# Differential-attention probabilities of a prompt chunk: combining the two softmax halves while they are turned on the tensor engine

A Trainium2 kernel in raw Bass, reviewed for correctness before it was run.

## The reference

~~~python
import math
import jax, jax.numpy as jnp
from jax import lax
import numpy as np
D_MODEL = 1024
BATCH = 1
SEQ = 1024
DEPTH = 1
DEC_BATCH = 8
DEC_SEQ = 4
PAST_LEN = 1024
PAGE_SIZE = 128
ATT_HEADS = 8
ATT_HEAD_DIM = 64
ATT_QK_W = ATT_HEADS * 2 * ATT_HEAD_DIM
ATT_V_W = ATT_HEADS * 2 * ATT_HEAD_DIM
Q_BLOCK = 128
S5_CH = 16
S5_WIDTH = D_MODEL
S5_GROUPS = S5_WIDTH // S5_CH
S5_STATE = 64
IN_COLS = 2 * ATT_QK_W + ATT_V_W + S5_WIDTH + 2 * D_MODEL
IN_SPLITS = (ATT_QK_W,
             2 * ATT_QK_W,
             2 * ATT_QK_W + ATT_V_W,
             2 * ATT_QK_W + ATT_V_W + S5_WIDTH,
             2 * ATT_QK_W + ATT_V_W + S5_WIDTH + D_MODEL)
PEER_HEADS = 8
PEER_KEY_DIM = 256
PEER_N_KEYS = 128
PEER_N_EXPERTS = PEER_N_KEYS * PEER_N_KEYS
PEER_TOPK = 16
PEER_BLOCK = 128
RMS_EPS = 1e-6
kernel_name = "hybrid_diffattn_s5_peer_step"
def rms_norm(x, g):
    xf = x.astype(jnp.float32)
    y = xf * lax.rsqrt(jnp.mean(xf * xf, axis=-1, keepdims=True) + RMS_EPS)
    return (y * g.astype(jnp.float32)).astype(x.dtype)
def lambda_init(layer):
    return 0.8 - 0.6 * math.exp(-0.3 * layer)
def diff_attention(q, k, v, q_pos, k_pos, lam):
    q1, q2 = q[..., :ATT_HEAD_DIM], q[..., ATT_HEAD_DIM:]
    k1, k2 = k[..., :ATT_HEAD_DIM], k[..., ATT_HEAD_DIM:]
    scale = ATT_HEAD_DIM ** -0.5
    mask = k_pos[None, :] <= q_pos[:, None]
    def probs(qa, ka):
        s = jnp.einsum('bqhd,bkhd->bhqk', qa, ka).astype(jnp.float32) * scale
        s = jnp.where(mask, s, -jnp.inf)
        return jax.nn.softmax(s, axis=-1)
    p = probs(q1, k1) - lam * probs(q2, k2)
    return jnp.einsum('bhqk,bkhe->bqhe', p.astype(v.dtype), v)
def prompt_attention(q, k, v, lam):
    B, S = q.shape[:2]
    nb = S // Q_BLOCK
    qb = jnp.moveaxis(q.reshape(B, nb, Q_BLOCK, ATT_HEADS, 2 * ATT_HEAD_DIM), 1, 0)
    k_pos = jnp.arange(S)
    def one(args):
        i, qi = args
        q_pos = i * Q_BLOCK + jnp.arange(Q_BLOCK)
        return diff_attention(qi, k, v, q_pos, k_pos, lam)
    ob = lax.map(one, (jnp.arange(nb), qb))
    return jnp.moveaxis(ob, 0, 1).reshape(B, S, ATT_HEADS, 2 * ATT_HEAD_DIM)
def sample_attention(q, k_new, v_new, k_past, v_past, lam):
    past = k_past.shape[1]
    n_new = q.shape[1]
    k = jnp.concatenate([k_past, k_new], axis=1)
    v = jnp.concatenate([v_past, v_new], axis=1)
    q_pos = past + jnp.arange(n_new)
    k_pos = jnp.arange(past + n_new)
    return diff_attention(q, k, v, q_pos, k_pos, lam)
def s5_scan(u, h0_re, h0_im, a_re, a_im, log_step, b_re, b_im, c_re, c_im, d_skip):
    f32 = jnp.float32
    Bsz, L, _ = u.shape
    ug = u.reshape(Bsz, L, S5_GROUPS, S5_CH).astype(f32)
    a_re, a_im = a_re.astype(f32), a_im.astype(f32)
    dt = jnp.exp(log_step.astype(f32))[:, None]
    mag = jnp.exp(a_re * dt)
    ang = a_im * dt
    lb_re, lb_im = mag * jnp.cos(ang), mag * jnp.sin(ang)
    num_re, num_im = lb_re - 1.0, lb_im
    den = a_re * a_re + a_im * a_im
    f_re = (num_re * a_re + num_im * a_im) / den
    f_im = (num_im * a_re - num_re * a_im) / den
    b_re, b_im = b_re.astype(f32), b_im.astype(f32)
    bb_re = f_re[..., None] * b_re - f_im[..., None] * b_im
    bb_im = f_re[..., None] * b_im + f_im[..., None] * b_re
    bu_re = jnp.einsum('blgc,gpc->blgp', ug, bb_re)
    bu_im = jnp.einsum('blgc,gpc->blgp', ug, bb_im)
    h0_re, h0_im = h0_re.astype(f32), h0_im.astype(f32)
    bu_re = bu_re.at[:, 0].add(lb_re * h0_re - lb_im * h0_im)
    bu_im = bu_im.at[:, 0].add(lb_re * h0_im + lb_im * h0_re)
    ar = jnp.broadcast_to(lb_re, (1, L, S5_GROUPS, S5_STATE))
    ai = jnp.broadcast_to(lb_im, (1, L, S5_GROUPS, S5_STATE))
    def combine(e1, e2):
        a1r, a1i, b1r, b1i = e1
        a2r, a2i, b2r, b2i = e2
        return (a2r * a1r - a2i * a1i,
                a2r * a1i + a2i * a1r,
                a2r * b1r - a2i * b1i + b2r,
                a2r * b1i + a2i * b1r + b2i)
    _, _, hr, hi = lax.associative_scan(combine, (ar, ai, bu_re, bu_im), axis=1)
    y = (jnp.einsum('blgp,gcp->blgc', hr, c_re.astype(f32))
         - jnp.einsum('blgp,gcp->blgc', hi, c_im.astype(f32))
         + d_skip.astype(f32) * ug)
    return y.reshape(Bsz, L, S5_WIDTH).astype(u.dtype), hr[:, -1], hi[:, -1]
def peer_ffn(h, w_query, sub_keys, expert_u, expert_v):
    B, L, D = h.shape
    T = B * L
    n_blk = -(-T // PEER_BLOCK)
    pad = n_blk * PEER_BLOCK - T
    hf = jnp.pad(h.reshape(T, D), ((0, pad), (0, 0))).reshape(n_blk, PEER_BLOCK, D)
    half = PEER_KEY_DIM // 2
    def one(xb):
        q = (xb @ w_query).reshape(PEER_BLOCK, PEER_HEADS, PEER_KEY_DIM)
        s1 = jnp.einsum('thd,hkd->thk', q[..., :half], sub_keys[:, 0]).astype(jnp.float32)
        s2 = jnp.einsum('thd,hkd->thk', q[..., half:], sub_keys[:, 1]).astype(jnp.float32)
        v1, i1 = lax.top_k(s1, PEER_TOPK)
        v2, i2 = lax.top_k(s2, PEER_TOPK)
        cand = (v1[..., :, None] + v2[..., None, :]).reshape(PEER_BLOCK, PEER_HEADS, PEER_TOPK * PEER_TOPK)
        cidx = (i1[..., :, None] * PEER_N_KEYS + i2[..., None, :]).reshape(PEER_BLOCK, PEER_HEADS, PEER_TOPK * PEER_TOPK)
        sv, si = lax.top_k(cand, PEER_TOPK)
        eidx = jnp.take_along_axis(cidx, si, axis=-1)
        gate = jax.nn.softmax(sv, axis=-1)
        u_rows = expert_u[eidx]
        act = jax.nn.gelu(jnp.einsum('thkd,td->thk', u_rows, xb), approximate=False)
        w = (gate * act.astype(jnp.float32)).astype(xb.dtype)
        return jnp.einsum('thk,thkd->td', w, expert_v[eidx])
    out = lax.map(one, hf).reshape(n_blk * PEER_BLOCK, D)[:T]
    return out.reshape(B, L, D)
def trunk_layer(x, attend, h0_re, h0_im, lw, lam_init):
    B, L = x.shape[:2]
    h = rms_norm(x, lw['norm_mix_g'])
    proj = h @ lw['w_in']
    q, k, v, u, g_att, g_s5 = jnp.split(proj, IN_SPLITS, axis=-1)
    hs = (B, L, ATT_HEADS, 2 * ATT_HEAD_DIM)
    q, k, v = q.reshape(hs), k.reshape(hs), v.reshape(hs)
    att = attend(q, k, v)
    att = (rms_norm(att, lw['subln_g']) * (1.0 - lam_init)).reshape(B, L, ATT_V_W)
    s5y, hT_re, hT_im = s5_scan(u, h0_re, h0_im, lw['s5_a_re'], lw['s5_a_im'], lw['s5_log_step'],
                                lw['s5_b_re'], lw['s5_b_im'], lw['s5_c_re'], lw['s5_c_im'], lw['s5_d'])
    z = jax.nn.gelu(s5y, approximate=False)
    s5o = z * jax.nn.sigmoid(z @ lw['w_glu'] + lw['b_glu'])
    merged = (jax.nn.sigmoid(g_att) * (att @ lw['w_proj_att'])
              + jax.nn.sigmoid(g_s5) * (s5o @ lw['w_proj_s5']))
    x = x + merged @ lw['w_out']
    x = x + peer_ffn(rms_norm(x, lw['norm_ffn_g']), lw['peer_w_query'], lw['peer_sub_keys'],
                     lw['peer_u'], lw['peer_v'])
    return x, k, v, hT_re, hT_im
def setup_inputs(seed: int = 0) -> dict:
    key = jax.random.key(seed)
    ks = iter(jax.random.split(key, 40))
    f32 = jnp.float32
    def nrm(shape, scale):
        return jax.random.normal(next(ks), shape, f32) * scale
    HD2 = 2 * ATT_HEAD_DIM
    n_pages = PAST_LEN // PAGE_SIZE
    n_used = DEC_BATCH * n_pages
    n_phys = n_used + (n_used + 3) // 4
    perm = jax.random.permutation(next(ks), n_phys)
    page_table = perm[:n_used].reshape(DEC_BATCH, n_pages).astype(jnp.int32)
    G, P, C = S5_GROUPS, S5_STATE, S5_CH
    return {
        'x_prompt': nrm((BATCH, SEQ, D_MODEL), 1.0),
        'x_sample': nrm((DEC_BATCH, DEC_SEQ, D_MODEL), 1.0),
        'cache_k': nrm((DEPTH, n_phys, PAGE_SIZE, ATT_HEADS, HD2), 1.0),
        'cache_v': nrm((DEPTH, n_phys, PAGE_SIZE, ATT_HEADS, HD2), 1.0),
        'state_s5_re': nrm((DEPTH, DEC_BATCH, G, P), 0.3),
        'state_s5_im': nrm((DEPTH, DEC_BATCH, G, P), 0.3),
        'page_table': page_table,
        'norm_mix_g': 1.0 + nrm((DEPTH, D_MODEL), 0.02),
        'w_in': nrm((DEPTH, D_MODEL, IN_COLS), D_MODEL ** -0.5),
        'lambda_q1': nrm((DEPTH, ATT_HEAD_DIM), 0.1),
        'lambda_k1': nrm((DEPTH, ATT_HEAD_DIM), 0.1),
        'lambda_q2': nrm((DEPTH, ATT_HEAD_DIM), 0.1),
        'lambda_k2': nrm((DEPTH, ATT_HEAD_DIM), 0.1),
        'subln_g': 1.0 + nrm((DEPTH, HD2), 0.02),
        's5_a_re': -0.5 + nrm((DEPTH, G, P), 0.01),
        's5_a_im': jnp.pi * jnp.arange(P, dtype=f32) + nrm((DEPTH, G, P), 0.01),
        's5_log_step': jax.random.uniform(next(ks), (DEPTH, G), f32, math.log(1e-3), math.log(1e-1)),
        's5_b_re': nrm((DEPTH, G, P, C), C ** -0.5),
        's5_b_im': nrm((DEPTH, G, P, C), C ** -0.5),
        's5_c_re': nrm((DEPTH, G, C, P), P ** -0.5),
        's5_c_im': nrm((DEPTH, G, C, P), P ** -0.5),
        's5_d': nrm((DEPTH, G, C), 1.0),
        'w_glu': nrm((DEPTH, S5_WIDTH, S5_WIDTH), S5_WIDTH ** -0.5),
        'b_glu': nrm((DEPTH, S5_WIDTH), 0.02),
        'w_proj_att': nrm((DEPTH, ATT_V_W, D_MODEL), ATT_V_W ** -0.5),
        'w_proj_s5': nrm((DEPTH, S5_WIDTH, D_MODEL), S5_WIDTH ** -0.5),
        'w_out': nrm((DEPTH, D_MODEL, D_MODEL), D_MODEL ** -0.5),
        'norm_ffn_g': 1.0 + nrm((DEPTH, D_MODEL), 0.02),
        'peer_w_query': nrm((DEPTH, D_MODEL, PEER_HEADS * PEER_KEY_DIM), D_MODEL ** -0.5),
        'peer_sub_keys': nrm((DEPTH, PEER_HEADS, 2, PEER_N_KEYS, PEER_KEY_DIM // 2), (PEER_KEY_DIM // 2) ** -0.5),
        'peer_u': nrm((DEPTH, PEER_N_EXPERTS, D_MODEL), D_MODEL ** -0.5),
        'peer_v': nrm((DEPTH, PEER_N_EXPERTS, D_MODEL), PEER_HEADS ** -0.5),
        'norm_final_g': 1.0 + nrm((D_MODEL,), 0.02),
    }
def reference(x_prompt, x_sample, cache_k, cache_v, state_s5_re, state_s5_im, page_table,
              norm_mix_g, w_in, lambda_q1, lambda_k1, lambda_q2, lambda_k2, subln_g,
              s5_a_re, s5_a_im, s5_log_step, s5_b_re, s5_b_im, s5_c_re, s5_c_im, s5_d,
              w_glu, b_glu, w_proj_att, w_proj_s5, w_out,
              norm_ffn_g, peer_w_query, peer_sub_keys, peer_u, peer_v, norm_final_g):
    f32 = jnp.float32
    xp, xs = x_prompt, x_sample
    n_seq, n_pages = page_table.shape
    kp, vp, srp, sip, ksm, vsm, srs, sis = [], [], [], [], [], [], [], []
    for l in range(DEPTH):
        lam_init = lambda_init(l)
        lam = (jnp.exp(jnp.sum(lambda_q1[l].astype(f32) * lambda_k1[l].astype(f32)))
               - jnp.exp(jnp.sum(lambda_q2[l].astype(f32) * lambda_k2[l].astype(f32)))
               + lam_init)
        lw = {
            'norm_mix_g': norm_mix_g[l], 'w_in': w_in[l], 'subln_g': subln_g[l],
            's5_a_re': s5_a_re[l], 's5_a_im': s5_a_im[l], 's5_log_step': s5_log_step[l],
            's5_b_re': s5_b_re[l], 's5_b_im': s5_b_im[l], 's5_c_re': s5_c_re[l], 's5_c_im': s5_c_im[l],
            's5_d': s5_d[l], 'w_glu': w_glu[l], 'b_glu': b_glu[l],
            'w_proj_att': w_proj_att[l], 'w_proj_s5': w_proj_s5[l], 'w_out': w_out[l],
            'norm_ffn_g': norm_ffn_g[l], 'peer_w_query': peer_w_query[l],
            'peer_sub_keys': peer_sub_keys[l], 'peer_u': peer_u[l], 'peer_v': peer_v[l],
        }
        h0 = jnp.zeros((xp.shape[0], S5_GROUPS, S5_STATE), f32)
        xp, k_p, v_p, hr_p, hi_p = trunk_layer(
            xp, lambda q, k, v: prompt_attention(q, k, v, lam), h0, h0, lw, lam_init)
        k_past = cache_k[l][page_table].reshape(n_seq, n_pages * PAGE_SIZE, ATT_HEADS, 2 * ATT_HEAD_DIM)
        v_past = cache_v[l][page_table].reshape(n_seq, n_pages * PAGE_SIZE, ATT_HEADS, 2 * ATT_HEAD_DIM)
        xs, k_s, v_s, hr_s, hi_s = trunk_layer(
            xs, lambda q, k, v: sample_attention(q, k, v, k_past, v_past, lam),
            state_s5_re[l], state_s5_im[l], lw, lam_init)
        kp.append(k_p); vp.append(v_p); srp.append(hr_p); sip.append(hi_p)
        ksm.append(k_s); vsm.append(v_s); srs.append(hr_s); sis.append(hi_s)
    y_prompt = rms_norm(xp, norm_final_g)
    y_sample = rms_norm(xs, norm_final_g)
    return (y_prompt, y_sample,
            jnp.stack(kp), jnp.stack(vp), jnp.stack(srp), jnp.stack(sip),
            jnp.stack(ksm), jnp.stack(vsm), jnp.stack(srs), jnp.stack(sis))
_drawn_inputs = setup_inputs
def setup_inputs(seed=0):
    import zlib
    import numpy as np
    out = dict(_drawn_inputs(seed))
    spreads = {}
    factors = {'lambda_q1': 3.188,
     'lambda_k1': 7.491,
     'subln_g': 3.288,
     's5_a_re': 15.081,
     'b_glu': 36.666,
     'norm_final_g': 7.503,
     'lambda_k2': 4.144,
     'norm_ffn_g': 3.607}
    for name, (base, spread) in spreads.items():
        noise = np.random.default_rng([zlib.crc32(name.encode()), seed]).standard_normal(out[name].shape)
        drawn = base * np.exp(spread * noise) if base else spread * noise
        out[name] = __import__('jax').numpy.asarray(drawn.astype(out[name].dtype))
    for name, factor in factors.items():
        out[name] = (out[name] * factor).astype(out[name].dtype)
    return out
~~~

## The kernel before

This version passed the check below.

Parts that the change does not touch are left out, as marked.

~~~python
from contextlib import ExitStack
import math
from collections import namedtuple
import numpy as np
import concourse.bass as bass
from concourse import mybir
F32 = mybir.dt.float32
U32 = mybir.dt.uint32
I32 = mybir.dt.int32
ALU = mybir.AluOpType
ACT = mybir.ActivationFunctionType
AX = mybir.AxisListType
P = 128
D = 1024
KC = D // P
SEQ = 1024
NSEQ, NNEW = 8, 4
NS = NSEQ * NNEW
T = SEQ + NS
TT = SEQ // P
NC3 = 3
CW = T // NC3
H = 8
HD = 64
G, PS5, CH = 64, 64, 16
GP = G // 2
ST8 = 8
NCH = SEQ // ST8
PAGES = 8
PH, PK, TOPK = 8, 128, 16
NE = PK * PK
EPS = 1e-6
LAM_INIT = 0.8 - 0.6 * math.exp(-0.3 * 0)
NEG = -1e30
LOWEST = -3e38
ARENA = 52992
ROUND = 1.5 * 2 ** 23
TWO_PI = (6.28125, 0.00193500518798828125, 2 * math.pi - 6.28125 - 0.00193500518798828125)
SIN_AT = 12
T_QK, T_GS, T_GLU, T_GA, T_QUERY = 0, 16, 32, 40, 56
def hybrid_step(nc, dr, out):
    root = ExitStack()
    with root:
        def sem(name):
            return root.enter_context(nc.semaphore(name))
        def sbuf(stack, name, shape, dt=F32):
            return stack.enter_context(nc.sbuf_tensor(name, shape, dt))
        ps = root.enter_context(nc.psum_tensor("ps", [P, 8, 512], F32))
# ... lines 49 to 66 left out
        NUG = P + NSEQ
# ... lines 68 to 82 left out
        NORM_GROUPS = ((0, 4), (4, TT + 1))
        SQ_DVE = (3, 7)
        TAKEN_ACT = (5, TT)
# ... lines 86 to 90 left out
        with nc.Block() as block:
            @block.sync
            def _(sp):
                for t in range(TT + 1):
                    sp.dma_start(xt[0:x_rows(t), t, :], dr["x"][t * P:t * P + x_rows(t), :]).then_inc(x_in[t], 16)
                    if t == 1:
                        sp.dma_start(ident[:, :], dr["ident"]).then_inc(ident_in, 16)
                        sp.dma_start(g_mix[:, :], dr["g_mix"]).then_inc(ident_in, 16)
                sp.dma_start(g_ffn[:, :], dr["g_ffn"]).then_inc(const_in, 16)
# ... lines 100 to 148 left out
            def _(dve):
# ... lines 150 to 166 left out
                for n, (a, b) in enumerate(NORM_GROUPS):
# ... lines 168 to 178 left out
                    for t in range(a, b):
                        nc.vector.tensor_scalar(factors[:, t, :], ident[:, :], ss[:, t:t + 1], None, ALU.mult).then_inc(f_done, 1)
                for t in range(2, TT + 1):
                    if t not in TAKEN_ACT:
# ... lines 183 to 212 left out
        SUP = 8
        NSUP = NCH // SUP
# ... lines 215 to 217 left out
        scr_h = nc.dram_tensor("scr_h", (P, KC * T), F32, kind="Internal").ap()
        par_in = sem("par_in")
        u_ready, u_free = sem("u_ready"), sem("u_free")
        U_PARTS = ((0, 4), (4, 6), (6, 7), (7, KC))
        u_out, ug_in = [sem(f"u_out{k}") for k in range(2)], [sem(f"ug_in{k}") for k in range(len(U_PARTS))]
        par_a, par_v, spill = sem("par_a"), sem("par_v"), sem("spill")
        scr_u = nc.dram_tensor("scr_u", (D, ST8, P), F32, kind="Internal").ap()
        scr_us = nc.dram_tensor("scr_us", (D, NNEW, NSEQ), F32, kind="Internal").ap()
        k_ready, k_free, k_d, cl_ready = sem("k_ready"), sem("k_free"), sem("k_d"), sem("cl_ready")
        toe_zero, toe_in, low_zero, ug_zero = sem("toe_zero"), sem("toe_in"), sem("low_zero"), sem("ug_zero")
        W_U = T // 3
        N_U = W_U // ST8
# ... lines 230 to 406 left out
        BG, BL = GP // 2, GP // 4
# ... lines 408 to 411 left out
        N_LOCAL = 3 * (GP // BG) * (SUP - 1)
        N_CARRIED = N_LOCAL + 1 + 4 * (NSUP - 1)
        LATE_GROUPS = ((0, BL // 2), (BL // 2, BL), (BL, 2 * BL), (2 * BL, 3 * BL), (3 * BL, GP))
        N_LATE = N_CARRIED + 4 * len(LATE_GROUPS)
# ... lines 416 to 431 left out
        scr_z = nc.dram_tensor("scr_z", (P, KC * T), F32, kind="Internal").ap()
        z_all = scr_z.rearrange("p (c t) -> p c t", c=KC)
        NYS = G // 16
# ... lines 435 to 578 left out
        NB = TT + 1
        CHUNKS = ((0, 2), (2, 5), (5, NB))
        DENSE = (4, 5)
        GATHERED = (0, 1, 2, 3, TT, 6, 7)
        SPOS = GATHERED.index(TT)
        Stage = namedtuple("Stage", "sp pe act dve pool")
        STAGES = ("glu", "s5", "v", "att", "dec", "ga", "out", "query")
        PAIR_PLAN = ((0, 0, 0, 0, 0, 0, 0, 4),
                     (7, 14, 9, 27, 0, 14, 7, 18),
                     (8, 15, 10, 28, 40, 15, 8, 16))
        PAIRS_BEFORE = [0]
        for plan in PAIR_PLAN:
            PAIRS_BEFORE.append(PAIRS_BEFORE[-1] + sum(plan))
        PAIRS_FRONT = PAIRS_BEFORE[-1]
        ROWS_AT = [PAIRS_BEFORE[c] + sum(PAIR_PLAN[c][:-1]) for c in range(len(CHUNKS))]
        h_all = scr_h.rearrange("p (c t) -> p c t", c=KC)
        NWB = 3
        TILES = (8, 16, 0, 16, 0, 16, 0, 16)
        FIRST_TILE = (T_GLU, T_GS, None, T_QK, None, T_GA, None, T_QUERY)
        PER_CHUNK = sum(TILES)
        N_TILES = len(CHUNKS) * PER_CHUNK
        GATES_AHEAD = [0, 2] + [j for k in range(2, KC) for j in (2 * k - 3, 2 * k)] + [2 * KC - 3, 2 * KC - 1]
# ... lines 601 to 647 left out
        AT_FREE = 27268
        causal_first = lay(AT_FREE + 3 * D + 2944, [P])
        with nc.Block() as block:
# ... lines 651 to 673 left out
            def _(pe):
# ... lines 675 to 685 left out
                for q in range(KC):
                    if q >= 2:
                        pe.wait_ge(yp_free, 2 * (q - 1))
                    pe.wait_ge(rec, N_CARRIED + 4 * (1 + [lo <= 4 * q < hi for lo, hi in LATE_GROUPS].index(True)))
                    for j in range(4):
                        gp = 4 * q + j
# ... lines 692 to 764 left out
        SJ = 8
        scr_k = nc.dram_tensor("scr_k", (H, P, T), F32, kind="Internal").ap()
        scr_x1 = nc.dram_tensor("scr_x1", (T, D), F32, kind="Internal").ap()
        scr_s = nc.dram_tensor("scr_s", (NB, P, 2 * PH * PK), F32, kind="Internal").ap()
        scr_t = nc.dram_tensor("scr_t", (2, P, KC, P), F32, kind="Internal").ap()
        scr_w = nc.dram_tensor("scr_w", (P // SJ, P, 2 * P, SJ), F32, kind="Internal").ap()
        scr_o = nc.dram_tensor("scr_o", (NS, D), F32, kind="Internal").ap()
        A = 27268
# ... lines 773 to 776 left out
        RING, AHEAD = 8, 6
        HEADS_AT = [0]
        for b in GATHERED:
            HEADS_AT.append(HEADS_AT[-1] + (PH if b < TT else 2))
        HEADS = HEADS_AT[-1]
        SLOTS = HEADS * TOPK
        PAIRS = SLOTS // 2
        HALF = TOPK // 2
        LAST = PAIRS + 5
# ... lines 786 to 790 left out
        AT_FAR = A - 4 * TOPK * TOPK
# ... lines 792 to 810 left out
        DEC_FIRST = PAIRS_BEFORE[2] + sum(PAIR_PLAN[2][:STAGES.index("dec")])
        DENSE_STEP = (166, 167, 174, 175, 182, 183, 190, 191, 230, 231, 238, 239, 247, 247, 247, 247)
        IN_FRONT, BESIDE_GRID = 2 * PH - 4, (13, 15, 17, 19)
# ... lines 814 to 845 left out
        KEPT = CHUNKS[-1][0]
        kept = lay(0, [PH, TT - KEPT, 2 * PK])
        EARLY = 4
# ... lines 849 to 918 left out
        TAG = 1024.0
# ... lines 920 to 958 left out
        def nearest(n, found):
            return nc.vector.tensor_reduce(found, far[:, 0:n], AX.X, ALU.min, apply_absolute_value=True)
        def sort_head(dve, g, part):
            mine, i = scores_in[:, g % 4], head_block(g)
# ... lines 963 to 977 left out
        CHOICE = {0: (0, 0), 1: (0, 1), 2: (0, 2), 4: (1, 0), 5: (1, 1), 6: (1, 2), 9: None}
# ... lines 979 to 1098 left out
        def act_step(act, p):
# ... lines 1100 to 1106 left out
            if p < PAIRS:
# ... lines 1108 to 1121 left out
                if on_pe(p):
                    m, pattern = (NS, spread) if head_block(g) == SPOS else (P, ident[:, :])
                    act.wait_ge(wgt_d, p + 1)
                    for q in range(2):
# ... lines 1126 to 1147 left out
        def pe_step(pe, p):
            if not (0 < p <= PAIRS and on_pe(p - 1)):
                return
            for s in (2 * p - 2, 2 * p - 1):
# ... lines 1152 to 1159 left out
                for c in range(2):
                    last = nc.tensor.matmul(ps[0:m, 6 + c, :], diag[:, n % 4, 0:m],
                                            ring[s % RING][:, D + 512 * c:D + 512 * (c + 1)],
                                            start=start, stop=stop, skip_group_check=True)
                last.then_inc(v_pe, 1)
        done_pairs = {"pool": -2, "dve": -2, "act": -2, "pe": -2}
# ... lines 1166 to 1188 left out
        FIRST_PAIRS = (-2, -2, -2, -2, -1, -1, -1, 0, 0, 0, 1, 1, 2, 2, 3, 4)
        FIRST_GATES = (-2, -2, -2, -2, -2, -2, -2, -1, -1, 0, 1, 1, 2, 2, 3, 4)
# ... lines 1191 to 1200 left out
        def sem_again(name):
            return spent.pop() if spent else sem(name)
        ex, pT = lay(0, [2, 2, SEQ]), lay(4096, [SEQ // P, P])
        vslot, ko = lay(5120, [2, TT + 1, P]), lay(7424, [2, 4, P])
        def att_small(at):
# ... lines 1206 to 1208 left out
        AT_SMALL = (AT_FREE + 3 * D, 21504, 21504)
        qs, ks = lay(25600, [H, NS]), lay(25856, [H, NS])
        kslot, qslot = att_small(AT_SMALL[-1])[0:2]
        names = ("ko_ready", "ko_free", "s_ready", "m_ready", "e_ready", "l_ready", "p_ready",
                 "t_ready", "t_free", "o_ready", "o_free", "ss_ready", "rt_ready", "on_ready", "oT_ready", "oT_free",
                 "qs_ready", "part")
        (ko_ready, ko_free, s_ready, m_ready, e_ready, l_ready, p_ready, t_ready, t_free,
         o_ready, o_free, ss_ready, rt_ready, on_ready, oT_ready, oT_free, qs_ready, part) = (sem(n) for n in names)
        side_gate, side_merged = sem("side_gate"), sem("side_merged")
# ... lines 1218 to 1249 left out
        def stage_merge(c, stage, fold):
# ... lines 1251 to 1279 left out
            def on_pe(pe):
                pe.wait_ge(hz_in, 16 + 128 * c)
                if fold:
                    pe.wait_ge(e_ready, 2 * units)
                    pe.wait_ge(oT_free, (c + 1) * H)
                if ends_sample:
                    pe.wait_ge(kt_free, 2 * N_PAGES)
                    pe.wait_ge(on_free, NSEQ)
                for n, j in enumerate(GATES_AHEAD if ends_sample else range(2 * KC)):
# ... lines 1289 to 1296 left out
                    if ends_sample and j == 1:
                        pe.wait_ge(n_v, 5)
                        for h in range(H):
                            last = nc.tensor.transpose(ps[:, 4, h * NS:(h + 1) * NS], osm[0:NS, h, :], ident[0:NS, 0:NS])
                        last.then_inc(n_pe, 1)
                        pe.wait_ge(n_a, 2)
# ... lines 1303 to 1375 left out
                        elif k:
                            pe.wait_ge(fv, fv0 - 1 + n % 4 // 2)
                        else:
                            pe.wait_ge(fa, fa0 - 1 + n % 4 // 2)
                        for kc in range(KC):
                            last = nc.tensor.matmul(ps[0:rows, n % 4, :], hT[:, kc, (b - b0) * P:(b - b0) * P + rows],
                                                    v_slab[:, k, kc, :], start=(kc == 0), stop=(kc == KC - 1))
                        last.then_inc(v_ready, 1)
                    peer_pe(pe, share(c, "v", b - b0, b1 - b0))
            def on_act(act):
                for b in range(b0, b1):
                    rows, tok = block_rows(b)
                    peer_act(act, share(c, "v", b - b0, b1 - b0))
                    if b >= 2:
                        act.wait_ge(v_out[b % 2], 16 * (b // 2))
                    for k in range(2):
                        act.wait_ge(v_ready, 2 * b + k + 1)
                        nc.scalar.activation(vst[0:rows, b % 2, 512 * k:512 * (k + 1)], ps[0:rows, (2 * b + k) % 4, :],
                                             ACT.Copy).then_inc(v_free, 1)
            def on_dve(dve):
                peer_dve(dve, share(c, "v", 0, 1))
            def on_pool(pool):
                peer_pool(pool, share(c, "v", 0, 1))
            return Stage(on_sp, on_pe, on_act, on_dve, on_pool)
        def stage_attention(c):
            lo, hi = chunk_cols(c)
            b0, b1 = CHUNKS[c]
            W, m0, fa0, fv0, u0, h0_ = hi - lo, first_tile(c, "att"), n_fa, n_fv, n_units, c * H
            nf = min(b1, TT) - b0
            sampled = b1 == NB
            hT, attT = lay(AT_H, [KC, W]), lay(AT_S5O, [KC, W])
            stores = 2 if sampled else 1
            N, early = H * nf, nf > 2
            kslot, qslot, causal, nmax, coef, ssq, junk_a, osb, lsum, rsum = att_small(AT_SMALL[c])
            zT, mT = lay(AT_Z0, [KC, W]), lay(AT_MT, [KC, W])
            def kq_tile(h, k):
                return m0 + 2 * h + 1 - k if c else first_kq(h, k)
            def side_of(e):
                return (e, None) if e < KC else (KC + (e - KC) // 2, (e - KC) % 2)
            def turned(n):
                h = (n - 2) // nf - 1
                return h if (n - 2) % nf == 0 and 0 <= h < H else None
            def rooted(n):
                h = (n - 1) // nf - 1
                return h if (n - 1) % nf == 0 and 0 <= h < H else None
            LATE, all_pairs = 3, share(c, "att", N - 1, N)
            def beside_unit(n):
                if c == 0:
                    return all_pairs
                return min(share(c, "att", n + 1, N), all_pairs - LATE) if n + 1 < N else all_pairs - LATE + 1
            ko_before, hist_before, k_before = 16 * c * (H // 2), max(0, c - 1) * (H // 2), c * (H // 2)
            def on_sp(sp):
                def head_in(h):
                    if c:
                        sp.dma_start(kslot[:, h % 2, 0:lo], scr_k[h, :, 0:lo]).then_inc(hist_in[h % 2], 16)
                    sp.dma_start(vslot[:, h % 2, 0:b0 + nf, :],
                                 out["v"][0:(b0 + nf) * P, h * P:(h + 1) * P].rearrange("(t p) n -> p t n", p=P)
                                 ).then_inc(vh_in[h % 2], 16)
                def k_rows_out(h):
                    sp.wait_ge(ko_free, h0_ + h + 1)
                    sp.dma_start(out["k"][lo:lo + nf * P, h * P:(h + 1) * P].rearrange("(t p) n -> p t n", p=P),
                                 ko[:, h % 2, 0:nf, :]).then_inc(ko_out[h % 2], 16)
                    if sampled:
                        sp.dma_start(out["k"][SEQ:T, h * P:(h + 1) * P], ko[0:NS, h % 2, nf, :]).then_inc(ko_out[h % 2], 16)
                    else:
                        sp.dma_start(scr_k[h, :, lo:hi], kslot[:, h % 2, lo:hi]).then_inc(k_out[h % 2], 16)
                for b in range(b1 - 2, b1):
# ... lines 1443 to 1468 left out
                for h in range(H if c else 0):
                    for j in (2 * h + 2, 2 * h + 3):
                        load_tile(sp, m0 + j - 2 + NWB)
                    if h + 1 < H:
                        if h:
                            sp.wait_ge(o_ready, u0 + h * nf)
                            if not sampled:
                                sp.wait_ge(k_out[(h - 1) % 2], 16 * (k_before + (h - 1) // 2 + 1))
                            head_in(h + 1)
                        k_rows_out(h + 1)
            def on_pe(pe):
# ... lines 1480 to 1498 left out
                def k_by_token(h):
                    pe.wait_ge(fa, fa0 + h + 1)
                    for t in range(nf):
                        last = nc.tensor.transpose(ps[:, 7, t * P:(t + 1) * P], kslot[:, h % 2, lo + t * P:lo + (t + 1) * P],
                                                   ident[:, :])
                    if sampled:
                        last = nc.tensor.transpose(ps[0:NS, 7, nf * P:(nf + 1) * P], kslot[:, h % 2, SEQ:T], ident[:, :])
                    last.then_inc(ko_ready, 1)
                def scores(h, i):
                    u, at = u0 + h * nf + i, b0 + i
                    if i == 0:
                        pe.wait_ge(fa, fa0 + h + 1)
                        if c:
                            pe.wait_ge(hist_in[h % 2], 16 * (hist_before + h // 2 + 1))
                    if u > u0:
                        pe.wait_ge(e_ready, 2 * u)
                    for n in range(at // 4 + 1):
                        w = min(512, (at + 1) * P - 512 * n)
                        for b in range(2):
                            half = slice(64 * b, 64 * b + 64)
                            nc.tensor.matmul(ps[:, 2 * b + n, 0:w], qslot[half, h % 2, i * P:(i + 1) * P],
                                             kslot[half, h % 2, 512 * n:512 * n + w], start=True, stop=True)
                    for b in range(2):
                        last = nc.tensor.matmul(ps[:, 2 * b + at // 4, at % 4 * P:(at % 4 + 1) * P], ident[:, :], causal,
                                                start=False, stop=True, skip_group_check=True)
                    last.then_inc(s_ready, 1)
                def turn_outputs(h):
                    pe.wait_ge(on_ready, h0_ + h + 1)
                    for t in range(nf):
                        last = nc.tensor.transpose(ps[:, 6, t * P:(t + 1) * P], osb[:, h % 2, t, :], ident[:, :])
                    last.then_inc(oT_ready, 1)
                def unit(n):
                    h, i = n // nf, n % nf
                    u, at, more = u0 + n, b0 + i, h + 1 < H
                    crossing = i == nf - 1
                    if n + 1 < N and (early or not crossing):
                        scores((n + 1) // nf, (n + 1) % nf)
                    if c == 0:
                        side_tile(3 * h + i)
                    pe.wait_ge(p_ready, u + 1)
                    if n:
                        pe.wait_ge(t_free, u)
                    for j in range(at + 1):
                        last = nc.tensor.transpose(ps[:, 4 + j // 4, (j % 4) * P:(j % 4 + 1) * P],
                                                   ex[:, u % 2, 0, j * P:(j + 1) * P], ident[:, :])
                    last.then_inc(t_ready, 1)
                    if n:
                        pe.wait_ge(o_free, u)
                    if turned(n) is not None:
                        turn_outputs(turned(n))
                    if more and i == 0:
                        k_tile(h + 1)
                    if more and i == 1:
                        q_tile(h + 1)
                    pe.wait_ge(t_free, u + 1)
                    if i == 0:
                        pe.wait_ge(vh_in[h % 2], 16 * (k_before + h // 2 + 1))
                    if turned(n) is not None:
                        pe.wait_ge(oT_free, h0_ + turned(n) + 1)
                    for j in range(at + 1):
                        last = nc.tensor.matmul(ps[:, 6, 0:P], pT[:, j, :], vslot[:, h % 2, j, :],
                                                start=(j == 0), stop=(j == at))
                    last.then_inc(o_ready, 1)
                    peer_pe(pe, beside_unit(n))
                    if more and crossing:
                        k_by_token(h + 1)
                        if not early:
                            scores(h + 1, 0)
                    if c == 0 and crossing:
                        side_tile(3 * h + 2)
                if c == 0:
                    pe.wait_ge(hz_in, 16)
                else:
                    pe.wait_ge(v_free, 2 * b1)
                pe.wait_ge(at_in, 16 * (c + 1))
                k_tile(0)
                q_tile(0)
                k_by_token(0)
# ... lines 1577 to 1585 left out
            def on_act(act):
                def k_in(h):
                    act.wait_ge(acc_ready, kq_tile(h, 1) + 1)
                    if h >= 2 and not sampled:
                        act.wait_ge(k_out[h % 2], 16 * (k_before + h // 2))
                    nc.scalar.activation(kslot[:, h % 2, lo:hi], ps[:, 7, 0:W], ACT.Copy).then_inc(fv, 1)
# ... lines 1592 to 1594 left out
                def k_rows(h):
# ... lines 1596 to 1598 left out
                    last = nc.scalar.activation(ko[:, h % 2, 0:nf, :].rearrange("p t n -> p (t n)"), ps[:, 7, 0:nf * P], ACT.Copy)
                    if sampled:
                        last = nc.scalar.activation(ko[0:NS, h % 2, nf, :], ps[0:NS, 7, nf * P:(nf + 1) * P], ACT.Copy)
                    last.then_inc(ko_free, 1)
                def exps(h, i):
                    u, w = u0 + h * nf + i, (b0 + i + 1) * P
                    for b in range(2):
                        act.wait_ge(m_ready, 2 * u + b + 1)
                        nc.scalar.activation(ex[:, u % 2, b, 0:w], ps[:, 2 * b:2 * b + 2, :].rearrange("p a n -> p (a n)")[:, 0:w],
                                             ACT.Exp, bias=nmax[:, u % 2, b:b + 1],
                                             accum_out=lsum[:, u % 4, b:b + 1]).then_inc(e_ready, 1)
                def output_in(h, i):
                    u = u0 + h * nf + i
# ... lines 1612 to 1638 left out
                def unit(n):
# ... lines 1640 to 1647 left out
                    if turned(n) is not None:
                        outputs(turned(n))
                    if n + 1 < N and (early or not crossing):
                        exps((n + 1) // nf, (n + 1) % nf)
                    if n:
# ... lines 1653 to 1664 left out
                    if more and crossing:
                        k_rows(h + 1)
                        if not early:
                            exps(h + 1, 0)
                if c:
# ... lines 1670 to 1675 left out
                for n in range(N):
                    unit(n)
                output_in(H - 1, nf - 1)
                squares(H - 1, nf - 1)
                for n in range(N, N + 3):
                    if turned(n) is not None:
                        outputs(turned(n))
                    if rooted(n) is not None:
                        peer_act(act, max(all_pairs - 1, -2))
                        roots(rooted(n))
                peer_act(act, all_pairs)
            def on_dve(dve):
                def samples_in(h):
                    dve.wait_ge(fa, fa0 + h + 1)
                    dve.wait_ge(fv, fv0 + h + 1)
                    nc.vector.tensor_copy(qs[:, h, :], qslot[:, h % 2, nf * P:W])
                    nc.vector.tensor_copy(ks[:, h, :], kslot[:, h % 2, SEQ:T]).then_inc(qs_ready, 1)
                def maxima(h, i):
                    u, w = u0 + h * nf + i, (b0 + i + 1) * P
                    dve.wait_ge(s_ready, u + 1)
                    for b in range(2):
                        nc.vector.tensor_reduce(nmax[:, u % 2, b:b + 1],
                                                ps[:, 2 * b:2 * b + 2, :].rearrange("p a n -> p (a n)")[:, 0:w],
                                                AX.X, ALU.max, negate=True).then_inc(m_ready, 1)
                def probabilities(h, i):
                    u, w = u0 + h * nf + i, (b0 + i + 1) * P
                    dve.wait_ge(e_ready, 2 * u + 2)
                    nc.vector.reciprocal(rsum[:, u % 4, :], lsum[:, u % 4, :]).then_inc(l_ready, 1)
                    dve.wait_ge(l_ready, 2 * u + 1)
                    nc.vector.scalar_tensor_tensor(coef[:, u % 2, :], lsum[:, u % 4, 0:1], neg_lam[:, 1:2], rsum[:, u % 4, 1:2],
                                                   ALU.mult, ALU.mult).then_inc(l_ready, 1)
                    dve.wait_ge(l_ready, 2 * u + 2)
                    e0, e1 = ex[:, u % 2, 0, 0:w], ex[:, u % 2, 1, 0:w]
                    nc.vector.scalar_tensor_tensor(e0, e1, coef[:, u % 2, 0:1], e0, ALU.mult, ALU.add).then_inc(p_ready, 1)
                def means(h):
                    dve.wait_ge(part, u0 + (h + 1) * nf)
                    s2 = (1.0 - LAM_INIT) ** 2
                    nc.vector.tensor_scalar(ssq[:, h % 2, 0:nf], ssq[:, h % 2, 0:nf], 1 / (P * s2), EPS / s2, ALU.mult, ALU.add
                                            ).then_inc(ss_ready, 1)
                def normalised(h):
                    n, r = 2 * (h0_ + h), ssq[:, h % 2, 0:nf]
                    dve.wait_ge(rt_ready, n + 1)
                    nc.vector.reciprocal(r, r).then_inc(rt_ready, 1)
                    dve.wait_ge(rt_ready, n + 2)
                    nc.vector.tensor_tensor(osb[:, h % 2, 0:nf, :], osb[:, h % 2, 0:nf, :], r.unsqueeze(2).broadcast_to([P, nf, P]),
                                            ALU.mult).then_inc(on_ready, 1)
                def side_product(e):
                    g, half = side_of(e)
                    if half == 0:
                        return
                    dve.wait_ge(side_gate, g + 1)
                    if half is None:
                        nc.vector.tensor_tensor(side_s5[:, g, :], zT[:, g, :], side_g[:, g % 2, :], ALU.mult).then_inc(gl_used, 1)
                    else:
                        dve.wait_ge(acc_ready, first_side(e) + 1)
                        nc.vector.tensor_tensor(mT[:, g - KC, :], ps[:, (1, 3, 5)[e % 3], 0:W], side_g[:, g % 2, :],
                                                ALU.mult).then_inc(side_merged, 1)
                def unit(n):
                    h, i = n // nf, n % nf
                    more, crossing = h + 1 < H, i == nf - 1
                    probabilities(h, i)
                    begin_pair(dve, beside_unit(n))
                    if n + 1 < N and (early or not crossing):
                        maxima((n + 1) // nf, (n + 1) % nf)
                    if c == 0 and i == 0 and h:
                        side_product(3 * h - 2)
                        side_product(3 * h - 1)
# ... lines 1743 to 1747 left out
                    if more and crossing:
                        if sampled:
                            samples_in(h + 1)
                        if not early:
                            maxima(h + 1, 0)
                    if c == 0 and crossing:
                        side_product(3 * h)
                peer_dve(dve, share(c, "att", 0, N))
                if sampled:
                    samples_in(0)
                maxima(0, 0)
# ... lines 1759 to 1772 left out
        NK = SEQ + NS
        ROWS = 2 * H * NNEW
        NKB, NVB = 3, 4
# ... lines 1776 to 1784 left out
        N_PAGES = NSEQ * PAGES
        N_STEPS = N_PAGES + 12
        LAST_SEQ = N_PAGES - PAGES
        KEY_HOME = {LAST_SEQ: 1, LAST_SEQ + 1: 2, LAST_SEQ + 2: 0, N_PAGES - 1: 1}
# ... lines 1789 to 1812 left out
        def stage_sample(c):
# ... lines 1814 to 1851 left out
            def on_pe(pe):
                def page_scores(n):
# ... lines 1854 to 1857 left out
                    for h in range(H):
                        last = nc.tensor.matmul(flat_s[:, p * P:(p + 1) * P], qpad[:, h * ROWS:(h + 1) * ROWS],
                                                kT[:, n % 2, h, :], start=(h == 0), stop=(h == H - 1), skip_group_check=True)
                    last.then_inc(page_used, 1)
                def probabilities_back(s):
# ... lines 1863 to 1865 left out
                    for p in range(PAGES + 1):
                        w = P if p < PAGES else NS
                        last = nc.tensor.matmul(ps[0:w, 7, p * NS:(p + 1) * NS], es[0:ROWS, p * P:p * P + w], pick[0:ROWS, :],
                                                start=True, stop=True, skip_group_check=True)
                    last.then_inc(ptn_ready, 1)
                def page_outputs(m):
# ... lines 1872 to 1876 left out
                    for h in range(H):
                        last = nc.tensor.matmul(out_rows(h), pTs[0:P, p, NNEW * h:NNEW * (h + 1)], home[:, h * P:(h + 1) * P],
                                                start=(p == 0), stop=False, skip_group_check=True)
                    last.then_inc(v_used, 1)
                    if p == PAGES - 1:
                        for h in range(H):
                            last = nc.tensor.matmul(out_rows(h), pTs[0:NS, PAGES, NNEW * h:NNEW * (h + 1)],
                                                    v_new[0:NS, h * P:(h + 1) * P], start=False, stop=True, skip_group_check=True)
                        last.then_inc(on_acc, 1)
                pe.wait_ge(e_ready, 2 * units)
                pe.wait_ge(oT_free, H * len(CHUNKS))
                for n in range(N_STEPS):
# ... lines 1889 to 1891 left out
                    if n < N_PAGES:
                        pe.wait_ge(kp_in[n % NKB], 16 * (n // NKB + 1))
                        for t in (2 * n, 2 * n + 1):
                            if t >= 3:
                                pe.wait_ge(kt_free, t - 2)
                            for j in range(4):
                                h = 4 * (t % 2) + j
                                last = nc.tensor.transpose(ps[:, t % 3, j * P:(j + 1) * P], kpg[:, n % NKB, h * P:(h + 1) * P],
                                                           ident[:, :])
                            last.then_inc(kt_ready, 1)
                    if p == 1 and 0 < s <= NSEQ:
# ... lines 1903 to 1910 left out
                    if n < N_PAGES and p == PAGES - 1:
                        page_scores(n)
                        for h in range(H):
                            last = nc.tensor.matmul(flat_s[:, SEQ:NK], qpad[:, h * ROWS:(h + 1) * ROWS], ks[:, h, :],
                                                    start=(h == 0), stop=(h == H - 1), skip_group_check=True)
                        last.then_inc(sn_ready, 1)
                    peer_pe(pe, share(c, "dec", n + 4, n_all))
# ... lines 1918 to 1943 left out
            def on_dve(dve):
# ... lines 1945 to 1960 left out
                for n in range(N_STEPS):
# ... lines 1962 to 1989 left out
                    if n < N_PAGES and p == PAGES - 1:
# ... lines 1991 to 1993 left out
                        dve.wait_ge(sn_masked, s + 1)
                        nc.vector.tensor_reduce(nm_s[0:ROWS, :], flat_s[:, 0:NK], AX.X, ALU.max, negate=True).then_inc(mn_ready, 1)
            def on_pool(pool):
                peer_pool(pool, share(c, "dec", N_STEPS + 3, n_all))
# ... lines 1998 to 2000 left out
        ht_out = sem_again("ht_out")
        attended = [at_in, ko_ready, ko_free, s_ready, m_ready, e_ready, l_ready, p_ready, t_ready, t_free, o_ready, o_free, ss_ready,
                    rt_ready, on_ready, oT_ready, oT_free, qs_ready, part, *hist_in, *vh_in,
                    dc_in, pg_in, q_zero, qp_ready, kt_ready, kt_free, page_used, sn_ready, v_used, sn_masked, mn_ready, en_ready,
# ... lines 2005 to 2009 left out
        def stage_out(c):
            lo, hi = chunk_cols(c)
            b0, b1 = CHUNKS[c]
            W = hi - lo
# ... lines 2014 to 2044 left out
            def on_pe(pe):
                def turn(b):
# ... lines 2047 to 2050 left out
                    for i in range(KC):
                        last = nc.tensor.transpose(ps[:, 4 + i // 4, (i % 4) * P:(i % 4) * P + rows],
                                                   hn[b % 2][0:rows, i * P:(i + 1) * P], ident[0:rows, 0:rows])
                    last.then_inc(g_xT, 1)
                pe.wait_ge(vs_in, 64 * c + 32)
# ... lines 2056 to 2116 left out
        def stage_queries(c):
# ... lines 2118 to 2120 left out
            nf = min(b1, TT) - b0
            sampled = b1 == NB
            h2T = lay(AT_H2T, [KC, W])
            out_before = 16 * c * (PH // 2)
            def on_sp(sp):
# ... lines 2126 to 2129 left out
                def scores_out(h):
                    sp.wait_ge(s_copied, h0_ + h + 1)
                    cols = slice(2 * PK * h, 2 * PK * (h + 1))
                    if sampled:
                        sp.dma_start(scr_s[TT, 0:NS, cols], stage_n[0:NS, h % 2, :]).then_inc(s_out[h % 2], 16)
                    else:
# ... lines 2136 to 2148 left out
            def on_pe(pe):
                def head_scores(h, k):
# ... lines 2151 to 2159 left out
                    for t in range(b1 - b0):
                        rows = P if t < nf else NS
                        last = nc.tensor.matmul(ps[0:rows, at + t // 2, (t % 2) * 2 * PK + k * PK:(t % 2) * 2 * PK + (k + 1) * PK],
                                                qT[:, j % 2, t * P:t * P + rows], key, start=True, stop=True)
                    last.then_inc(s_acc, 1)
                pe.wait_ge(g_hT, b1)
# ... lines 2166 to 2174 left out
            def on_act(act):
                def copy_out(h):
# ... lines 2177 to 2179 left out
                    if h >= 2:
                        act.wait_ge(s_out[h % 2], out_before + 16 * (h // 2))
                    rows = kept[:, h] if sampled else stage_s[:, h % 2, 0:nf]
                    if c == 0 and h < EARLY:
                        nc.scalar.activation(kept_first[:, h], flat[:, 0:2 * PK], ACT.Copy)
                    last = nc.scalar.activation(rows.rearrange("p t n -> p (t n)"), flat[:, 0:nf * 2 * PK], ACT.Copy)
                    if sampled:
                        last = nc.scalar.activation(stage_n[0:NS, h % 2, :], flat[0:NS, nf * 2 * PK:(nf + 1) * 2 * PK], ACT.Copy)
                    last.then_inc(s_copied, 1)
# ... lines 2189 to 2204 left out
        n_fa, n_fv, n_units = n_fa + H, n_fv + H, n_units + H * (CHUNKS[0][1] - CHUNKS[0][0])
        with nc.Block(no_gpsimd_drain=True) as block:
            block.sync(first_attention.sp)
            block.tensor(first_attention.pe)
# ... lines 2209 to 2212 left out
        for c in range(len(CHUNKS)):
            if c:
                stages.append(stage_glu(c))
                n_fa += KC
                stages.append(stage_merge(c, "s5", False))
                n_fa, n_fv = n_fa + KC, n_fv + KC
                stages.append(stage_values(c))
# ... lines 2220 to 2249 left out
        NE_T, GROUP, NUR, NV, NG, NW, LAG = P, 4, 4, 4, 3, 4, 2
        NQ = 2 * P // GROUP
        h2d = lay(6656, [KC, 2 * P])
        u_rows, v_rows = lay(8704, [NUR, D]), lay(8704 + NUR * D, [NV, D])
        AT_CH = 8704 + (NUR + NV) * D
        chunk, u_turned = lay(AT_CH, [2, 2 * P, SJ]), lay(AT_CH + 4096, [2, KC, P])
        STORED = 8
        fresh = [lay(8704 + 4 * D * k, [P // SJ, STORED * GROUP, SJ]) for k in range(2)]
        dense_y, dense_junk = lay(AT_CH, [2, D]), lay(AT_CH + 4096, [2, D])
        AT_G = AT_CH + 6144
# ... lines 2260 to 2264 left out
        NH = len(hots)
# ... lines 2266 to 2273 left out
        WITH_GRID = end_pair(SPOS) + 2
# ... lines 2275 to 2281 left out
        with nc.Block() as block:
# ... lines 2283 to 2330 left out
            def _(pe):
                def turn_choice(j):
                    pe.wait_ge(gate2_d, j + 1)
                    for k in range(2):
                        nc.tensor.transpose(ps[:, j, k * P:(k + 1) * P], dense_e[j][:, k, :], ident[:, :])
                    nc.tensor.transpose(ps[:, j, 2 * P:3 * P], dense_tops[j], ident[:, :]).then_inc(t3_ready, 1)
                def turn_rows(e):
                    pe.wait_ge(ur_in[e % NUR], 16 * (e // NUR + 1))
# ... lines 2339 to 2513 left out
def _layouts(a):
# ... lines 2515 to 2566 left out
    d["spread"] = np.tile(np.eye(32, dtype=np.float32), (4, 1))
    d["iota16"] = np.broadcast_to(np.arange(16, dtype=np.float32), (128, 16))
    return {k: f(v) for k, v in d.items()}
_OUTS = {
    "y": (1056, 1024), "k": (1056, 1024), "v": (1056, 1024), "s5_prompt": (128, 64), "s5_sample": (128, 512),
}
def kernel(**inputs):
# ... lines 2574 to 2577 left out
    dr = {n: nc.dram_tensor("in_" + n, a.shape, mybir.dt.from_np(a.dtype), kind="ExternalInput").ap()
          for n, a in arrays.items()}
    out = {n: nc.dram_tensor("out_" + n, s, F32, kind="ExternalOutput").ap() for n, s in _OUTS.items()}
# ... lines 2581 to 2596 left out
~~~

## The change

The change takes the full-width combination `e0 + coef * e1` off the vector engine for the prompt chunk that has three blocks and no sample rows. The vector engine now builds only a 128×128 diagonal matrix of the coefficients, kept in an unused tail of `ex`. The tensor engine turns `e0` against the identity and then adds `e1` turned against that diagonal into the same PSUM columns. The first half no longer waits for `p_ready`, the vector work per unit shrinks and the tensor engine waits less.

~~~diff
--- before.py
+++ after.py
@@ -1405,8 +1405,10 @@
             sampled = b1 == NB
             hT, attT = lay(AT_H, [KC, W]), lay(AT_S5O, [KC, W])
             stores = 2 if sampled else 1
             N, early = H * nf, nf > 2
+            joined = early and not sampled
+            coef_diag = [ex[:, k, 1, (b0 + nf) * P:(b0 + nf + 1) * P] for k in range(2)] if joined else None
             kslot, qslot, causal, nmax, coef, ssq, junk_a, osb, lsum, rsum = att_small(AT_SMALL[c])
             zT, mT = lay(AT_Z0, [KC, W]), lay(AT_MT, [KC, W])
             def kq_tile(h, k):
                 return m0 + 2 * h + 1 - k if c else first_kq(h, k)
@@ -1534,14 +1536,25 @@
                     if n + 1 < N and (early or not crossing):
                         scores((n + 1) // nf, (n + 1) % nf)
                     if c == 0:
                         side_tile(3 * h + i)
-                    pe.wait_ge(p_ready, u + 1)
+                    if not joined:
+                        pe.wait_ge(p_ready, u + 1)
                     if n:
                         pe.wait_ge(t_free, u)
+                    if joined:
+                        pe.wait_ge(e_ready, 2 * u + 1)
+                        for j in range(at + 1):
+                            nc.tensor.matmul(ps[:, 4 + j // 4, (j % 4) * P:(j % 4 + 1) * P], ex[:, u % 2, 0, j * P:(j + 1) * P],
+                                             ident[:, :], start=True, stop=False, skip_group_check=True)
+                        pe.wait_ge(p_ready, u + 1)
                     for j in range(at + 1):
-                        last = nc.tensor.transpose(ps[:, 4 + j // 4, (j % 4) * P:(j % 4 + 1) * P],
-                                                   ex[:, u % 2, 0, j * P:(j + 1) * P], ident[:, :])
+                        if joined:
+                            last = nc.tensor.matmul(ps[:, 4 + j // 4, (j % 4) * P:(j % 4 + 1) * P], ex[:, u % 2, 1, j * P:(j + 1) * P],
+                                                    coef_diag[u % 2], start=False, stop=True, skip_group_check=True)
+                        else:
+                            last = nc.tensor.transpose(ps[:, 4 + j // 4, (j % 4) * P:(j % 4 + 1) * P],
+                                                       ex[:, u % 2, 0, j * P:(j + 1) * P], ident[:, :])
                     last.then_inc(t_ready, 1)
                     if n:
                         pe.wait_ge(o_free, u)
                     if turned(n) is not None:
@@ -1705,9 +1718,12 @@
                     nc.vector.scalar_tensor_tensor(coef[:, u % 2, :], lsum[:, u % 4, 0:1], neg_lam[:, 1:2], rsum[:, u % 4, 1:2],
                                                    ALU.mult, ALU.mult).then_inc(l_ready, 1)
                     dve.wait_ge(l_ready, 2 * u + 2)
                     e0, e1 = ex[:, u % 2, 0, 0:w], ex[:, u % 2, 1, 0:w]
-                    nc.vector.scalar_tensor_tensor(e0, e1, coef[:, u % 2, 0:1], e0, ALU.mult, ALU.add).then_inc(p_ready, 1)
+                    if joined:
+                        nc.vector.tensor_scalar(coef_diag[u % 2], ident[:, :], coef[:, u % 2, 0:1], None, ALU.mult).then_inc(p_ready, 1)
+                    else:
+                        nc.vector.scalar_tensor_tensor(e0, e1, coef[:, u % 2, 0:1], e0, ALU.mult, ALU.add).then_inc(p_ready, 1)
                 def means(h):
                     dve.wait_ge(part, u0 + (h + 1) * nf)
                     s2 = (1.0 - LAM_INIT) ** 2
                     nc.vector.tensor_scalar(ssq[:, h % 2, 0:nf], ssq[:, h % 2, 0:nf], 1 / (P * s2), EPS / s2, ALU.mult, ALU.add
~~~

## The check

The check is the build for the chip, then a run in the instruction-level simulator with its race detector on. The run must end, and the outputs must be finite and agree with the reference within bounds. The ways it can end:

A. it passes
B. a data race: two accesses to the same memory (SBUF, PSUM or DRAM) that nothing orders, a PSUM bank conflict among them
C. a semaphore race: a wait that different increments can meet, or an increment or clear that is not ordered with a wait and can change what the wait sees
D. deadlock or hang: instructions wait on each other for ever, whether the build finds the cycle, the simulator stops, or the run times out
E. NaN or inf turns up in an output or on the way
F. wrong values: finite, but they differ from the reference by more than the check allows
G. a read of memory that was never written or still holds another tile's data, or an access out of bounds
H. the build refuses the kernel: no space, an operand or instruction that the hardware rules do not allow, or a check of the builder such as low-precision accumulation
I. the chip stops the program with an error

## The review, before the run

**Where the new path runs.** `joined = early and not sampled`. Chunk 0 has nf = 2, so it is not early. Chunk 2 is sampled. Only chunk 1 (b0 = 2, nf = 3, `at` = 2, 3, 4) takes the path.

**Algebra.** With `ex` as the stationary operand, the first matmul gives e0ᵀ. The second gives out[k, q] = e1[q, k]·coef[q]. The sum is the old turned probability, so shapes and layout are right.

**`coef_diag` space.** It is columns 640:768 of `ex[:, k, 1]`. The widest exponential in chunk 1 has w = (2+2+1)·128 = 640, so the two do not overlap, and `pT` starts at 4096. The visible code puts nothing else there during this stage.

**Reuse of `ex` and the diagonal.**
- `exps(u+2)` waits on `m_ready`, which follows `s_ready` of `scores(u+2)`.
- The PE issues those scores in the next trip, after both matmul loops of unit u. PE matmuls complete in order, so the new reads of `ex[.., 1]` are covered.
- The DVE rewrites `coef_diag[u % 2]` after `e_ready >= 2u+6`, which lies behind the same chain.

**Semaphores.**
- `e_ready` rises by two per unit, b = 0 first, so `pe.wait_ge(e_ready, 2 * u + 1)` means e0 of this unit is written.
- The e1 reads follow `p_ready >= u+1`, which the DVE raises after `e_ready >= 2u+2`.
- `p_ready` still rises once per unit and `t_ready` once per unit. No new cycle appears: the DVE's diagonal does not depend on the PE's first loop.

**Earlier write to banks 4 and 5.** `t_free >= u` still guards the previous `pT` copy. At n = 0 the `e_ready` wait lies behind `maxima(0, 0)` on the DVE and the ACT's earlier work, so previous readers are done.

**Accumulation state in bank 4: the least trusted place.** The first loop runs over all j with `start=True, stop=False`, and four 128-column blocks share one 2 KiB bank through `4 + j // 4`. The Trainium skill's PSUM page says a starting matmul clears the written bits of the whole bank on the quadrants it touches, not just its own columns. The data stays but the bits go.

With at = 3, the trace in bank 4 is:
- j = 0 sets the bits of columns 0–127.
- j = 1 clears the bank and sets 128–255.
- j = 2 clears again and sets 256–383.
- j = 3 clears again and sets 384–511.

After the loop only columns 384–511 carry set bits. The second loop uses `start=False`. For j = 0, 1, 2 the bits are clear, so it overwrites e0ᵀ with coef·e1ᵀ. Only j = 3 adds.

| at | blocks that add | blocks that lose e0 |
|---|---|---|
| 2 | j = 2 | 0, 1 |
| 3 | j = 3 | 0, 1, 2 |
| 4 | j = 3 (bank 4), j = 4 (bank 5) | 0, 1, 2 |

The old transposes shared the bank safely because none accumulated. The causal-mask addition in `scores` is also safe: one start per bank, then one add. Here several groups are open at once in one bank, and `skip_group_check=True` silences the group check.

**Effect.** For prompt rows 256–639, the positive softmax is missing over the first two or three key blocks in all eight heads. Those blocks contribute only −λ·p2. The result is finite and fully written, so neither NaN nor an unwritten read follows. The RMS norm rescales each head's output but cannot restore the lost term, so `y` for those rows is far off. `k`, `v` and the S5 states are untouched.

**Other points.** DVE operands share a start quadrant. The fp32 matmul into fp32 PSUM is legal. Each output is 128 columns inside one bank.

**What would save it.** It would pass only if a start cleared just its own columns, contrary to the documented rule, and the simulator follows written bits.

Chances: A 8%, B 3%, C 1%, D 1%, E 1%, F 82%, G 1%, H 2%, I 1%.

Forecast: F

## The result

The version gave wrong values.

~~~text
output 0 (1, 1024, 1024): relative error 2.959e-01 (under 2e-2 is asked for); farthest at (0, 486, 832): -14.724760055541992 for 10.380672454833984
output 1 (8, 4, 1024): relative error 5.741e-06 (under 2e-2 is asked for); farthest at (7, 3, 731): -5.962779998779297 for -5.963073253631592
output 2 (1, 1, 1024, 8, 128): relative error 2.321e-06 (under 2e-2 is asked for); farthest at (0, 0, 207, 3, 127): -4.366692543029785 for -4.366722106933594
output 3 (1, 1, 1024, 8, 128): relative error 2.320e-06 (under 2e-2 is asked for); farthest at (0, 0, 177, 7, 84): 3.7709739208221436 for 3.7710018157958984
output 4 (1, 1, 64, 64): relative error 2.171e-05 (under 2e-2 is asked for); farthest at (0, 0, 24, 48): -0.00254445755854249 for -0.00253796624019742
output 5 (1, 1, 64, 64): relative error 2.368e-05 (under 2e-2 is asked for); farthest at (0, 0, 24, 51): -0.004756677430123091 for -0.004763294011354446
output 6 (1, 8, 4, 8, 128): relative error 2.146e-06 (under 2e-2 is asked for); farthest at (0, 5, 2, 2, 91): -3.5640015602111816 for -3.564023494720459
output 7 (1, 8, 4, 8, 128): relative error 2.168e-06 (under 2e-2 is asked for); farthest at (0, 5, 2, 7, 33): -4.3170247077941895 for -4.317054748535156
output 8 (1, 8, 64, 64): relative error 1.374e-05 (under 2e-2 is asked for); farthest at (0, 0, 58, 63): 0.16967590153217316 for 0.16973155736923218
output 9 (1, 8, 64, 64): relative error 1.412e-05 (under 2e-2 is asked for); farthest at (0, 3, 58, 58): -0.09837111830711365 for -0.09844005107879639
~~~

## The repair

A later version passed the same check. Against the failing version:

~~~diff
--- before.py
+++ after.py
@@ -1539,19 +1539,19 @@
                         side_tile(3 * h + i)
                     if not joined:
                         pe.wait_ge(p_ready, u + 1)
                     if n:
                         pe.wait_ge(t_free, u)
                     if joined:
                         pe.wait_ge(e_ready, 2 * u + 1)
                         for j in range(at + 1):
                             nc.tensor.matmul(ps[:, 4 + j // 4, (j % 4) * P:(j % 4 + 1) * P], ex[:, u % 2, 0, j * P:(j + 1) * P],
-                                             ident[:, :], start=True, stop=False, skip_group_check=True)
+                                             ident[:, :], start=(j % 4 == 0), stop=False, skip_group_check=True)
                         pe.wait_ge(p_ready, u + 1)
                     for j in range(at + 1):
                         if joined:
                             last = nc.tensor.matmul(ps[:, 4 + j // 4, (j % 4) * P:(j % 4 + 1) * P], ex[:, u % 2, 1, j * P:(j + 1) * P],
                                                     coef_diag[u % 2], start=False, stop=True, skip_group_check=True)
                         else:
                             last = nc.tensor.transpose(ps[:, 4 + j // 4, (j % 4) * P:(j % 4 + 1) * P],
                                                        ex[:, u % 2, 0, j * P:(j + 1) * P], ident[:, :])
                     last.then_inc(t_ready, 1)
~~~

## Why

The fault is the start flag in the first matmul loop of `unit` on the tensor engine, which runs only where `joined` holds. `joined = early and not sampled` selects chunk 1 (`b0` = 2, `nf` = 3), so `at` takes the values 2, 3 and 4.

The loop issues, for every `j`, a matmul from `ex[:, u % 2, 0, j * P:(j + 1) * P]` against `ident[:, :]` with `start=True, stop=False`. The second loop is meant to add the product with `coef_diag[u % 2]` using `start=False`. This asks up to four accumulation groups to be open at once in one PSUM bank, because the output is `ps[:, 4 + j // 4, (j % 4) * P:(j % 4 + 1) * P]`.

The Trainium skill's "PSUM — Partial Sum Buffer" says that a starting matmul clears the written bits of the whole 2 KiB bank on the quadrants it writes, while the data stays. Each output here covers 128 partitions, so all four quadrants are cleared.

With `at` = 3 the first loop runs in bank 4 as follows:
- `j` = 0 leaves columns 0–127 marked.
- `j` = 1 clears the bank and marks 128–255.
- `j` = 2 clears it and marks 256–383.
- `j` = 3 clears it and marks 384–511.

In the second loop, columns 0–383 have clear bits, so the matmuls overwrite the turned `e0` with the turned `coef * e1`. Only `j` = 3 adds. With `at` = 2 blocks 0 and 1 lose `e0`. With `at` = 4 blocks 0 to 2 lose it in bank 4, while block 4 is alone in bank 5 and adds correctly.

The affected prompt rows are 256 to 639. The lost term is the positive softmax half, so what remains is finite and wrong.

The run agrees. Output 0 has relative error 2.959e-01, and its farthest element is at row 486. That row is in block 3, which is the `at` = 3 case. The sample outputs, `k`, `v` and the S5 states do not depend on chunk 1's prompt attention, and all of them stay below 1e-4.

The repair changes one expression, `start=True` to `start=(j % 4 == 0)`. Now `j` = 0 clears bank 4 once, and `j` = 1, 2 and 3 find their columns' bits clear, so they overwrite whatever old data is there and set the bits. `j` = 4 does the same as the first matmul in bank 5. The bits of every used column are set when the second loop runs, so each of its matmuls adds. This cures the arithmetic itself. It is the idiom the same page gives for groups that share a bank on disjoint columns.

The rest of the change needed no repair. The tail of `ex` used for `coef_diag`, the `tensor_scalar` that fills it, the split waits on `e_ready` and `p_ready`, and the second loop are all unchanged in the version that passes. `skip_group_check=True` also stays. It did not cause the wrong sums, and the repaired version still passes with it.

The output gives only the farthest element and one overall error, not an error per row or per key block. The list of lost blocks therefore comes from the code and the PSUM rule, not from a printed value.

## On a chip

Yes, it would do harm on a chip: the PSUM skill page reports, as measured on trn2, that a second starting matmul in a bank and quadrant makes the first group's next non-starting matmul overwrite its partial sum, with no error raised. The chip would silently lose the `e0` term in the same blocks. The kernel itself was not run on a chip in anything shown.

## The review in hindsight

The forecast was right. The deciding step was to run the first loop over all `j` before any matmul of the second, and to write down after each `j` which columns of bank 4 still had their bits set. That showed only the last block of a bank could add. The review also explained why the old transposes were safe in the same bank: nothing accumulated on them. Its predicted range, rows 256–639 of `y` with `k`, `v` and the states untouched, fits the printed errors and the farthest element at row 486.

One safe verdict was stated more firmly than the printed code allows. For `n` = 0 the review says "previous readers are done" with banks 4 and 5, and it points to "the ACT's earlier work". The new path no longer waits for `p_ready` before its first write there, but `e_ready` is raised by the ACT's activation in `exps` behind its wait on `m_ready`, which the DVE raises in `maxima`, so the wait on `e_ready` covers the earlier ACT and DVE readers of those banks. The repaired version keeps the same wait and passes with the race detector on, so the verdict held.

## What to carry to other kernels

When transposes or single-shot matmuls that share a PSUM bank are turned into accumulating groups, list the matmuls in issue order and track the written bits: a start clears them over the whole bank on the quadrants it writes, while a write sets them only for its own columns on those quadrants. If several groups on disjoint columns are open together on the same quadrants of one bank, a start by any matmul but the first issued there clears the bits of the groups already begun; with a start on that first matmul alone, each later group's first matmul finds clear bits and overwrites. A layout that was safe while nothing accumulated is no evidence for the accumulating form.
